# Two-layer modulated trunk with recurrent, mLSTM and latent-attention branches and MLP

A Trainium2 kernel in Tile, and a series of changes to it. Each change is traced through the code, then its result is given.

The activations stay in eight [128, 768] tiles `x`, and each of two layers runs a mixing part (LRU, mLSTM, latent attention), an output projection and an MLP in eight groups of four hidden chunks. The phases are Python generators; `weave` always advances the one with the least accumulated cost, which fixes the order in which instructions are traced, and the dependences and semaphores between engines follow from that order. Most matmuls run as three passes over high and low parts that the scalar and vector engines split, with sums in the PSUM tags `p2` (three slots) and `p1` (two). SBUF tiles rotate through tags such as `z`, `ls`, `aw`, `t` and `raw` with fixed slot counts. The six modulation vectors of a layer live in the constant tile `modv[l]`, filled by `mod_block` at the start and by `mod_vec` and `mod_dot` as `filler` beside other work.

## The inputs

The reference program's inputs, by name, type and shape:

~~~text
x: float32 [1, 512, 1024]
c: float32 [1, 1024]
ctx: float32 [1, 256, 1024]
c_ctx: float32 [1024]
w_mod: float32 [2, 1024, 6144]
b_mod: float32 [2, 6144]
w_in: float32 [2, 1024, 2000]
mla_g_q: float32 [2, 256]
mla_w_uq: float32 [2, 256, 768]
mla_g_kv: float32 [2, 128]
mla_w_ukv: float32 [2, 128, 1024]
ml_gate_bias: float32 [2, 16]
lru_conv_w: float32 [2, 4, 256]
lru_conv_b: float32 [2, 256]
lru_w_a: float32 [2, 2, 4, 64, 64]
lru_b_a: float32 [2, 2, 256]
lru_w_x: float32 [2, 2, 4, 64, 64]
lru_b_x: float32 [2, 2, 256]
lru_lam: float32 [2, 2, 256]
w_out: float32 [2, 1024, 1024]
w_ff1: float32 [2, 1024, 4096]
w_ff2: float32 [2, 4096, 1024]
final_g: float32 [1024]
~~~

## The kernel

This version passes the check below. Parts that the changes do not touch are left out, as marked.

~~~python
from contextlib import ExitStack
import numpy as np
import concourse.bass as bass
import concourse.tile as tile
from concourse import mybir
from concourse._compat import with_exitstack
F32 = mybir.dt.float32
F32R = mybir.dt.float32r
I32 = mybir.dt.int32
AF = mybir.ActivationFunctionType
OP = mybir.AluOpType
AX = mybir.AxisListType
PSUM = bass.MemoryType.PSUM
L = 2
D = 1024
NK = 8
SEQ = 512
CTX = 256
T = CTX + SEQ
NB = T // 128
NF = 32
FB = 4
NMR = 6
PACE = {"gates": (1.0, 0.79), "lru": (0.67, 0.86), "mod": (1.32, 0.0), "ml": (1.21, 0.73),
        "tail": (1.5, 1.05), "ybc": (3.0, 3.28), "att": (1.0, 0.91), "dot": (6.9, 0.0),
        "inter": (1.2, 1.2), "scores": (1.02, 1.2), "products": (1.0, 1.0), "outputs": (0.33, 0.39),
        "lru0": (0.75, 1.57), "gates0": (3.9, 3.0), "queries": (0.6, 1.0)}
EPS = 1e-6
H = 4
NOPE = 128
ROPE = 64
VD = 128
QR = 256
KVR = 128
SCALE = (NOPE + ROPE) ** -0.5
DH = 64
GRID_W = 64
NEG = -1e30
COL_CONVW, COL_CONVB, COL_BA, COL_BX = 0, 8, 10, 14
COL_GQ, COL_GKV, COL_GB, COL_BMOD = 18, 20, 21, 22
NCOL_L = 70
COL_FG = L * NCOL_L
COL_C = COL_FG + 8
NCOLS = COL_C + 16
CST_ID, CST_COS, CST_MASK, CST_SIN = 0, 128, 128 + SEQ, 384 + SEQ
NCST = 1408
NT, NRAW = 7, 4
TAGS = (["t"] * NT + ["lx", "ls"] + ["z"] * 3, ["t"] * NT + ["z"])
BOTH = [(0, CTX), (CTX, T)]
LAT = [(CTX, T)]
HALVES = [(CTX, CTX + SEQ // 2), (CTX + SEQ // 2, T)]
PO = 1024 - T
@with_exitstack
def trunk_kernel(ctx, tc, ins, out, dbg=None):
    nc = tc.nc
    dma = nc.sync.dma_start
    act = nc.scalar.activation
    V = nc.vector
    mm = nc.tensor.matmul
    const = ctx.enter_context(tc.tile_pool(name="const", bufs=1))
    wp = ctx.enter_context(tc.tile_pool(name="wp", bufs=3))
    sl = ctx.enter_context(tc.tile_pool(name="sl", bufs=1))
    sp = ctx.enter_context(tc.tile_pool(name="sp", bufs=2))
    pp = ctx.enter_context(tc.tile_pool(name="pp", bufs=1, space=PSUM))
    dp = ctx.enter_context(tc.tile_pool(name="dp", bufs=1, space=bass.MemoryType.DRAM))
    gdma = nc.gpsimd.dma_start
    SLOTS = {"u": 16, "z": 16, "lx": 4, "ls": 4, "aw": 3, "t": NT}
    SB = 3120
    NARROW = ("u", "aw", "t")
    def slot(tag, name, dt=F32, shape=None):
        return view(sl.tile([128, T if tag in NARROW else SB // 4], dt, tag=tag, bufs=SLOTS[tag], name=name), shape)
    def view(t, shape):
        if shape is None:
            return t[:, :T]
        n = int(np.prod(shape))
        names = "abcd"[:len(shape)]
        return t[:, :n].rearrange(f"p ({' '.join(names)}) -> p {' '.join(names)}",
                                  **{c: v for c, v in zip(names[1:], shape[1:])})
    def ps2(name="p2"):
        return pp.tile([128, 1024], F32, tag="p2", bufs=3, name=name)
    def ps1(name="p1"):
        return pp.tile([128, 512], F32, tag="p1", bufs=2, name=name)
    def dump(key, ap):
        if dbg is not None and key in dbg:
            dma(dbg[key], ap)
    ident = const.tile([128, 128], F32, name="ident")
    dma(ident, ins["cst"][:, CST_ID:CST_ID + 128])
    cols = const.tile([128, NCOLS], F32, name="cols")
    dma(cols, ins["cols"])
    x = [const.tile([128, T], F32, name=f"x{k}") for k in range(NK)]
    lams = const.tile([128, L, 4], F32, name="lams")
    ones = const.tile([128, 1], F32, name="ones")
    nc.any.memset(ones, 1.0)
    nhalf = const.tile([128, 24], F32, name="nhalf")
    nc.any.memset(nhalf, -0.5)
    fold = const.tile([128, 2], F32, name="fold")
    V.reduce_sum(fold, ident.rearrange("p (j r) -> p r j", j=4)[:, 0:2], axis=AX.X)
    def col(l, c):
        return cols[:, l * NCOL_L + c:l * NCOL_L + c + 1]
    def run(g):
        for _ in g:
            pass
    def chain(*gens):
        for g in gens:
            yield from g
    def until(cond):
        while not cond():
            yield 0.3
    def slow(g, f):
        for c in g:
            yield f * c
    def weave(*gens):
        at = [[0.0, i, g] for i, g in enumerate(gens)]
        while any(e[2] is not filler for e in at):
            e = min(at)
            c = next(e[2], None)
            if c is None:
                at.remove(e)
            else:
                e[0] += c
                yield c
    def split_raw(src, shape):
        raw = wp.tile(shape, F32, tag="raw", bufs=NRAW, name="raw")
        dma(raw, src)
        hi = wp.tile(shape, F32R, tag="whi", name="whi")
        lo = wp.tile(shape, F32R, tag="wlo", name="wlo")
        nc.scalar.copy(hi, raw)
        V.tensor_tensor(lo, raw, hi.bitcast(F32), op=OP.subtract)
        return hi, lo
    def split_act(src, a, b, tag, name, shape=None, tag2=None, after=None):
        hi = slot(tag, name + "h", F32R, shape)
        lo = slot(tag2 or tag, name + "l", F32R, shape)
        h, w = (hi[:, a:b], lo[:, a:b]) if shape is None else (hi, lo)
        i0 = nc.scalar.copy(h, src)
        i1 = V.tensor_tensor(w, src, h.bitcast(F32), op=OP.subtract)
        if after is not None:
            after["last"] = i0, i1
        return hi, lo
    PASSES = ((0, 0), (0, 1), (1, 0))
    def mm3(dst, w, r, first, last):
        for i, (a, b) in enumerate(PASSES):
            mm(dst, w[a], r[b], start=first and i == 0, stop=last and i == 2)
    def dense(ps, wk, rk, segs, M=128, po=PO):
        n = len(wk)
        for k in range(n):
            for i, (a, b) in enumerate(PASSES):
                for t0, t1 in segs:
                    mm(ps[:M, po + t0:po + t1], wk[k][a], rk[k][b][:, t0:t1],
                       start=(k == 0 and i == 0), stop=(k == n - 1 and i == 2))
            yield 1e-3 * (segs[-1][1] - segs[0][0]) * 1.3
    def rsqrt(v, n):
        y = sp.tile([128, 24], F32, tag="rsq", bufs=2, name="rsq")[:, :n]
        nc.gpsimd.tensor_tensor(y, v, nhalf[:, :n], op=OP.pow)
        return y
    class Norm:
        def __init__(self, segs, n, name):
            self.segs, self.n, self.name = segs, n, name
            self.acc = None
        def add(self, c, segs=None):
            a, e = (segs or self.segs)[0][0], (segs or self.segs)[-1][1]
            if self.acc is None:
                self.acc, self.has = slot("z", self.name + "acc"), set()
            if a not in self.has:
                self.has.add(a)
                act(self.acc[:, a:e], c[:, a:e], AF.Square)
            else:
                sq = slot("aw", self.name + "sq")
                act(sq[:, a:e], c[:, a:e], AF.Square)
                V.tensor_tensor(self.acc[:, a:e], self.acc[:, a:e], sq[:, a:e], op=OP.add)
        def columns(self, seg, out=None):
# ... lines 171 to 173 left out
            for i in range(nb):
                mm(ps[:, i:i + 1], self.acc[:, a + 128 * i:a + 128 * i + 128], ones, start=True, stop=True)
            v = sp.tile([128, 24], F32, tag="rsv", bufs=2, name="rsv")
            V.tensor_scalar(v[:, :nb], ps[:, :nb], 1.0 / self.n, EPS, op0=OP.mult, op1=OP.add)
            return ps, rsqrt(v[:, :nb], nb)
        def spread(self, seg, ps, y):
            for i in range((seg[1] - seg[0]) // 128):
                mm(ps[:, 128 * i:128 * i + 128], y[:, i:i + 1].to_broadcast([128, 128]), ident, start=True, stop=True)
            return ps[:, :seg[1] - seg[0]]
        def rinv(self, seg):
            return self.spread(seg, *self.columns(seg))
    cs = const.tile([128, NK, 32], F32, name="cs")
    nc.gpsimd.memset(cs, 0.0)
    act(cs[:, :, 0:2], cols[:, COL_C:COL_C + 16].rearrange("p (k r) -> p k r", r=2), AF.Silu)
    modv = [const.tile([128, 6, NK, 2], F32, name=f"mod{l}") for l in range(L)]
    def mod_vec(l, v, pace):
        ps = ps1("modp")
        for k in range(NK):
            w = wp.tile([128, D], F32, tag="raw", bufs=NRAW, name="modw")
            dma(w, ins["w_mod"][k * 128:(k + 1) * 128, v * D:(v + 1) * D])
            for j in range(4):
                mm(ps[32 * j:32 * j + 32, :256], cs[:, k, :], w[:, 256 * j:256 * j + 256],
                   start=(k == 0), stop=(k == NK - 1))
            if k < NK - 1:
                yield pace
        st = slot("t", "modst", shape=[256])
        V.tensor_copy(st, ps[:, :256])
        pt = ps1("modt")
        for hh in range(2):
            nc.tensor.transpose(pt[:, 128 * hh:128 * hh + 128], st[:, 128 * hh:128 * hh + 128], ident)
        b0 = l * NCOL_L + COL_BMOD + v * NK
        for hh in range(2):
            o = modv[l][:, v].rearrange("p (j e) r -> p e j r", e=2)[:, hh]
            i0 = pt[:, 128 * hh:128 * hh + 128].rearrange("p (j r) -> p j r", j=4)[:, :, 0:2]
            i1 = cols[:, b0:b0 + NK].rearrange("p (j e) -> p e j", e=2)[:, hh].unsqueeze(2).to_broadcast([128, 4, 2])
            V.tensor_tensor(o, i0, i1, op=OP.add)
        if v in (1, 4):
            V.tensor_scalar(modv[l][:, v], modv[l][:, v], 1.0, None, op0=OP.add)
        yield pace
    def mod_rows(rows):
        for r in range(2):
            for i in range(2):
                rows.append(slot("z", "cb", shape=[512]))
        for r in range(2):
            for i in range(2):
                raw = slot("aw", "crow", shape=[512])
                dma(raw, ins["crow"][r:r + 1, 512 * i:512 * i + 512].to_broadcast([128, 512]))
                act(rows[2 * r + i], raw, AF.Silu)
                yield 1.0
    def mod_dot(l, v, pace, rows):
        conds = range(1 if l == L - 1 and v > 1 else 2)
        n = len(conds)
        acc = sp.tile([128, NK, 2, 2], F32, tag="modacc", bufs=1, name="modacc")
        for m in range(NK):
            w = wp.tile([128, D], F32, tag="raw", bufs=NRAW, name="modw")
            dma(w, ins["w_modT"][6 * l + v - NMR, m])
            junk = slot("aw", "modjunk", shape=[512])
            for r in conds:
                for i in range(2):
                    V.scalar_tensor_tensor(junk, w[:, 512 * i:512 * i + 512], 1.0, rows[2 * r + i], op0=OP.mult, op1=OP.mult,
                                           accum_out=acc[:, m, i, r:r + 1])
            yield pace
        o = modv[l][:, v, :, 0:n]
        V.tensor_tensor(o, acc[:, :, 0, 0:n], acc[:, :, 1, 0:n], op=OP.add)
        b0 = l * NCOL_L + COL_BMOD + v * NK
        V.tensor_tensor(o, o, cols[:, b0:b0 + NK].unsqueeze(2).to_broadcast([128, NK, n]), op=OP.add)
        if v in (1, 4):
            V.tensor_scalar(o, o, 1.0, None, op0=OP.add)
        yield pace
    def mod_load(j, tags):
        ws = []
        for k in range(NK):
            ws.append(slot(next(tags), "modw", shape=[2, 256]))
            dma(ws[k], ins["w_mod"][128 * k:128 * k + 128].rearrange("p (v c) -> p v c", c=D)[:, 0:2, 256 * j:256 * j + 256])
        return ws
    def mod_block(j, ws):
        ps = ps1("modp")
        for k in range(NK):
            mm(ps[32 * (k % 4):32 * (k % 4) + 32], cs[:, k, :], ws[k], start=(k < 4), stop=(k >= 4))
        st = slot("t", "modst", shape=[2, 2, 128])
        V.tensor_copy(st, ps.rearrange("p (v h c) -> p v h c", v=2, h=2))
        pt = ps1("modt")
        for v in range(2):
            for h in range(2):
                o = 4 * v + 2 * h
                mm(pt[:, o:o + 2], st[:, v, h], fold, start=True, stop=True)
        b = cols[:, COL_BMOD:COL_BMOD + 2 * NK].rearrange("p (v m) -> p v m", v=2)[:, :, 2 * j:2 * j + 2]
        o = modv[0][:, 0:2, 2 * j:2 * j + 2]
        V.tensor_tensor(o, pt[:, 0:8].rearrange("p (v h r) -> p v h r", v=2, r=2),
                        b.unsqueeze(3).to_broadcast([128, 2, 2, 2]), op=OP.add)
        V.tensor_scalar(o[:, 1], o[:, 1], 1.0, None, op0=OP.add)
    def cond(seg):
        return 1 if seg[0] == 0 else 0
    def new_u():
        return [(slot("u", "uh", F32R), slot("u", "ul", F32R)) for _ in range(NK)]
    def modulate(l, v, s, rinv, chunks, u):
        r, Q = cond(s), slice(*s)
        for k in chunks:
            xn = slot("aw", "xn")
            scale, shift = [modv[l][:, v + i, k, r:r + 1] for i in (1, 0)]
            V.scalar_tensor_tensor(xn[:, Q], x[k][:, Q], scale, rinv, op0=OP.mult, op1=OP.mult)
            hi, lo = u[k]
            act(hi[:, Q], xn[:, Q], AF.Identity, bias=shift)
            V.scalar_tensor_tensor(lo[:, Q], xn[:, Q], shift, hi[:, Q].bitcast(F32), op0=OP.add, op1=OP.subtract)
    class Modulated:
        EARLY = 4
        def __init__(self, l, v, segs, norm):
            self.l, self.v, self.segs, self.norm = l, v, segs, norm
        def early(self):
            s = self.segs[0]
            self.u, self.rinv = new_u(), self.norm.rinv(s)
            yield
            for k in range(0, self.EARLY, 2):
                modulate(self.l, self.v, s, self.rinv, (k, k + 1), self.u)
                yield
        def finish(self, first):
            s, e = self.segs
            modulate(self.l, self.v, s, self.rinv, range(self.EARLY, NK), self.u)
            for k in range(NK):
                if k == 4:
                    y = self.norm.columns(e)
                if k == 6:
                    rinv = self.norm.spread(e, *y)
                    modulate(self.l, self.v, e, rinv, (0,), self.u)
                first.step(s, k)
            for k in range(NK):
                if k:
                    modulate(self.l, self.v, e, rinv, (k,), self.u)
                first.step(e, k)
                yield 2e-3 * (e[1] - e[0])
    class Output:
        def __init__(self, segs, norm):
            self.segs, self.norm = segs, norm
        def chunk(self, s, rinv, k):
            o = slot("u", "o")
            V.scalar_tensor_tensor(o[:, s[0]:s[1]], x[k][:, s[0]:s[1]], cols[:, COL_FG + k:COL_FG + k + 1],
                                   rinv, op0=OP.mult, op1=OP.mult)
            (dma, nc.scalar.dma_start)[k % 2](out[:, k, s[0] - CTX:s[1] - CTX], o[:, s[0]:s[1]])
        def early(self):
            s = self.segs[0]
            self.rinv, self.rest = self.norm.rinv(s), list(range(NK))
            yield
            while self.rest:
                self.chunk(s, self.rinv, self.rest.pop(0))
                yield
        def finish(self):
            s, e = self.segs
            y = self.norm.columns(e)
            for k in self.rest:
                self.chunk(s, self.rinv, k)
            rinv = self.norm.spread(e, *y)
            for k in range(NK):
                self.chunk(e, rinv, k)
    def gated_add(l, v, m, ps, segs, po=PO):
        for s in segs:
            r = cond(s)
            V.scalar_tensor_tensor(x[m][:, s[0]:s[1]], ps[:, po + s[0]:po + s[1]],
                                   modv[l][:, v, m, r:r + 1], x[m][:, s[0]:s[1]],
                                   op0=OP.mult, op1=OP.add)
    def wchunks(hl):
        return [(hl[0][:, k], hl[1][:, k]) for k in range(NK)]
    def out_proj(l, y, sweeps, norm, after):
        early = after.early()
# ... lines 337 to 348 left out
        def __init__(self, wks, rk, Ms):
            self.wks, self.rk, self.Ms = wks, rk, Ms
            self.ps = [ps2("first") for _ in wks]
        def step(self, s, k):
            for ps, wk, M in zip(self.ps, self.wks, self.Ms):
                for i, (a, b) in enumerate(PASSES):
                    mm(ps[:M, PO + s[0]:PO + s[1]], wk[k][a][:, :M], self.rk[k][b][:, s[0]:s[1]],
                       start=(k == 0 and i == 0), stop=(k == NK - 1 and i == 2))
    def in_chunk(l, u, c, segs, got, M=128):
        w = wchunks(split_raw(ins["w_inc"][l, c], [128, NK, 128]))
        ps = ps2("inp")
        yield from dense(ps, [(a[:, :M], b[:, :M]) for a, b in w], u, segs, M)
        got(ps)
    def in_gates(l, u, z):
# ... lines 363 to 371 left out
        else:
            raw, hi, lo = [[wp.tile([128, NK, 128], dt, tag=t, bufs=NRAW if t == "raw" else 3, name=t) for _ in range(3)]
                           for t, dt in (("raw", F32), ("whi", F32R), ("wlo", F32R))]
            def load(j):
                for c in range(3):
                    dma(raw[c][:, 2 * j:2 * j + 2], ins["w_inc"][l, c, :, 2 * j:2 * j + 2])
            def split(j):
                for c in range(3):
                    r, h, o = [t[c][:, 2 * j:2 * j + 2] for t in (raw, hi, lo)]
                    nc.scalar.copy(h, r)
                    nc.gpsimd.tensor_tensor(o, r, h.bitcast(F32), op=OP.subtract)
# ... lines 383 to 390 left out
    def in_kvq(l, u, z, t0):
        z["kt"] = [slot("z", "kt", shape=[NB, 128]) for _ in range(2)]
        z["vt"] = [slot("z", "vt", shape=[NB, 2, DH + 1]) for _ in range(2)]
        for t in z["vt"]:
            nc.any.memset(t[:, :, :, DH:DH + 1], 1.0)
        for half in range(2):
            ws = [split_raw(ins["w_inkv"][l, half, i], [128, 4, 256]) for i in range(2)]
            for b in range(NB):
                ps = ps2("kvp")
                for k in range(NK):
                    w = ws[k // 4]
                    bs = slice(128 * b, 128 * b + 128)
                    mm3(ps[:, :256], (u[k][0][:, bs], u[k][1][:, bs]),
                        (w[0][:, k % 4], w[1][:, k % 4]), k == 0, k == NK - 1)
                    if k % 2:
                        yield 0.66
                for p in range(2):
                    pv = ps[:, 128 * p:128 * p + 128]
                    if half == 0:
                        nc.scalar.copy(z["kt"][p][:, b], pv)
                    else:
                        nc.scalar.copy(z["vt"][p][:, b, :, 0:DH], pv.rearrange("p (h d) -> p h d", h=2))
        z["q"] = [slot("z", "mlq") for _ in range(2)]
        for c in range(2):
            yield from in_chunk(l, u, 3 + c, BOTH if t0 == 0 else LAT,
                                lambda ps: act(z["q"][c][:, t0:], ps[:, PO + t0:], AF.Copy, scale=DH ** -0.5))
    def in_mla(l, u, z, t0):
        lat = BOTH if t0 == 0 else LAT
        z["ckv"] = slot("z", "ckv")
        def got_kv(ps):
            nc.scalar.copy(z["ckv"], ps[:, PO:])
            norm = Norm(BOTH, KVR, "ckvn")
            norm.add(z["ckv"])
            for s in BOTH:
                V.scalar_tensor_tensor(z["ckv"][:, s[0]:s[1]], z["ckv"][:, s[0]:s[1]], col(l, COL_GKV), norm.rinv(s),
                                       op0=OP.mult, op1=OP.mult)
# ... lines 427 to 439 left out
        qs = sp.tile([128, 2, NB], F32, tag="qsc", bufs=1, name="qsc")
# ... lines 441 to 456 left out
            def got(ps):
                g = slot("aw", "gelu")
                act(g[:, t0:], ps[:, PO + t0:], AF.Gelu_apprx_tanh)
                V.tensor_tensor(z["gb"][c][:, t0:], z["gb"][c][:, t0:], g[:, t0:], op=OP.mult)
                dump(f"yC{c}.{l}", z["gb"][c])
            yield from in_chunk(l, u, 5 + c, lat, got)
    def lru(l, z, t0):
        wl = wp.tile([128, 2, 2, 2, 128], F32, tag="raw", bufs=NRAW, name="lruw")
        dma(wl, ins["w_lru"][l])
        lam = lams[:, l]
        t = sp.tile([128, 6, 4], F32, tag="lrus", bufs=1, name="lrus")
# ... lines 468 to 482 left out
        hb = sp.tile([128, 8], F32, tag="lrub", bufs=1, name="lrub")
# ... lines 484 to 546 left out
    R = 36
    def ml_gates(l, z):
        kg = z["kg"]
        def row(tag, name, init=False):
            t = slot(tag, name)[:R]
            if init:
                nc.any.memset(t, 0.0)
            return t
# ... lines 555 to 598 left out
        P = slice(0, 4)
        V.tensor_copy(w2[P, 0:128], r[P, 0:128])
        V.tensor_tensor(c3(w2[P, 128:]), c3(r[P, 128:]), bc(m[P, 127:T - 1:128], NB - 1), op=OP.add)
        P = slice(32, 36)
# ... lines 603 to 618 left out
        wold = sp.tile([128, 2, 2, NB], F32, tag="wold", bufs=1, name="wold")
# ... lines 620 to 629 left out
        rd = dp.tile([2, 4, T], F32, name=f"r{l}")
# ... lines 631 to 634 left out
    def mlstm(l, z, t0):
        b0 = t0 // 128
        r, colt, wold = z["r"], z["colt"], z["wold"]
        def ccol(i, off, d, h, b):
            c = off + 32 * d + h
            return colt[i][:, b, c:c + 1]
# ... lines 641 to 650 left out
        C = [view(t, [NB, 2, DH + 1]) for t in z["spare"][4:6]]
# ... lines 652 to 679 left out
        B = slice(b0, NB)
        sT, nd = {}, {}
        def weights(h, d, w):
            w["w"] = wT = slot("aw", "wT")
            gdma(wT[:, t0:], r[d, h:h + 1, t0:].to_broadcast([128, T - t0]))
            for b in range(b0, NB):
                V.scalar_tensor_tensor(wT[:, 128 * b:128 * b + 128], wT[:, 128 * b:128 * b + 128], ccol(0, 0, d, h, b),
                                       z["mask"][:, d], op0=OP.add, op1=OP.add)
            act(wT[:, t0:], wT[:, t0:], AF.Exp)
        def scores(h):
            p, hp = h // 2, slice(64 * (h % 2), 64 * (h % 2) + 64)
            sT[h] = ps2("sT")
            for b in range(b0, NB):
                bs = slice(128 * b, 128 * b + 128)
                mm(sT[h][:, PO + 128 * b:PO + 128 * b + 128], kT[p][hp, bs], z["q"][p][hp, bs], start=True, stop=True)
# ... lines 695 to 709 left out
        def products(h, d, w):
            p, j, wT = h // 2, h % 2, w["w"]
            w["pn"] = ps1("pn")
            for b in range(b0, NB):
                mm(w["pn"][:, 65 * b:65 * b + 65], wT[:, 128 * b:128 * b + 128], z["vt"][p][:, b, j], start=True, stop=True)
        def output(h, d, w):
# ... lines 716 to 718 left out
            den = sp.tile([128, NB, 1], F32, tag="den", bufs=2, name="den")
# ... lines 720 to 729 left out
        def finish(p):
            ms = sp.tile([128, NB, 2], F32, tag="hms", bufs=2, name="hms")
            sq = slot("aw", "hsq", shape=[NB, 2, DH])
            act(sq[:, B], hsum[p][:, B], AF.Square)
            V.reduce_sum(ms[:, B], sq[:, B], axis=AX.X)
            V.tensor_scalar(ms[:, B], ms[:, B], 4.0 / DH, 4.0 * EPS, op0=OP.mult, op1=OP.add)
            ri = rsqrt(ms[:, B].rearrange("p b h -> p (b h)"), nbl * 2).rearrange("p (b h) -> p b h", h=2)
            yield PACE["tail"][l]
            for j in range(2):
                V.tensor_tensor(hsum[p][:, B, j], hsum[p][:, B, j], ri[:, :, j:j + 1].to_broadcast([128, nbl, DH]),
                                op=OP.mult)
                yield 0.4
            yield from until(lambda: z["gates"] > p and (p == 0 or z["qk"]))
            pt = ps2("hT")
            for b in range(b0, NB):
                nc.tensor.transpose(pt[:, PO + 128 * b:PO + 128 * b + 128],
                                    hsum[p][:, b].rearrange("p h d -> p (h d)"), ident)
            V.scalar_tensor_tensor(z["o"][p][:, t0:], z["o"][p][:, t0:], 1.0, pt[:, PO + t0:], op0=OP.add, op1=OP.mult)
            dump(f"yB{p}.{l}", z["o"][p])
            yield 1.3
# ... lines 750 to 774 left out
    def wsl(w, a):
        return w[0][:, a:a + 128], w[1][:, a:a + 128]
# ... lines 777 to 784 left out
    def mla_queries(l, z, t0):
        lat = BOTH if t0 == 0 else LAT
        wn = wp.tile([128, H, QR], F32, tag="raw", bufs=NRAW, name="raw")
        dma(wn, ins["w_uqn"][l])
        wk = wp.tile([128, H, KVR], F32, tag="raw", bufs=NRAW, name="raw")
        dma(wk, ins["w_uk"][l])
        wc = [wp.tile([128, 2, H * KVR], F32R, tag=t, name=t) for t in ("whi", "wlo")]
# ... lines 792 to 815 left out
        def latent(h):
            ps = ps2("qkp")
            yield from dense(ps, [wsl((wc[0][:, c], wc[1][:, c]), KVR * h) for c in range(2)], z["cq"], lat)
            z["qk"].append(split_act(ps[:, PO + t0:], t0, T, "uuzz"[h], "qk", after=z))
        def tokens():
            pt = ps2("ckvT")
            for b in range(NB):
                nc.tensor.transpose(pt[:, PO + 128 * b:PO + 128 * b + 128], z["ckv"][:, 128 * b:128 * b + 128], ident)
            z["ckvT"] = split_act(pt[:, PO:], 0, T, "u", "ckvT")
            z["ckvn"] = split_act(z["ckv"], 0, T, "u", "ckv")
            yield 1.0
# ... lines 827 to 835 left out
    def attention(l, z, t0):
        lat = BOTH if t0 == 0 else LAT
        ckv, ckvT, kr = z["ckvn"], z["ckvT"], z["kr"]
        raw = wp.tile([128, 512], F32, tag="raw", bufs=NRAW, name="raw")
        dma(raw, ins["w_uv"][l])
        wuv = split_act(raw, 0, 512, "u", "wuv")
        z["yA"] = []
        def scores(b):
# ... lines 844 to 846 left out
            S = ps2("S")
            for i, (wa, ra) in enumerate(PASSES):
                for a, e in ks:
                    mm(S[:, PO + a:PO + e], z["qk"][h][wa][:, qs], ckv[ra][:, a:e], start=(i == 0), stop=False)
            for a, e in ks:
                mm(S[:, PO + a:PO + e], z["qr"][h][:, qs], kr[0][:, a:e], start=False, stop=False)
            for a, e in ks:
                mm(S[:, PO + a:PO + e], z["qr"][h][:, qs], kr[1][:, a:e], start=False, stop=True)
            Sv = S[:, PO:PO + nkey]
            mx = sp.tile([128, 4], F32, tag="mx", bufs=4, name="mx")
            V.reduce_max(mx[:, 0:1], Sv, axis=AX.X)
            V.tensor_tensor(mx[:, 1:2], mx[:, 0:1], z["qsc"][:, 1, qb:qb + 1], op=OP.mult)
            pr = slot("aw", "pr")
            act(pr[:, :nkey], Sv, AF.Exp, scale=z["qsc"][:, 0, qb:qb + 1], bias=mx[:, 1:2], accum_out=mx[:, 2:3])
            V.reciprocal(mx[:, 3:4], mx[:, 2:3])
            V.tensor_scalar(pr[:, :nkey], pr[:, :nkey], mx[:, 3:4], None, op0=OP.mult)
            b["pr"] = pr
        def transpose(b):
            nkb, qi, pr = b["nkey"] // 128, b["qi"], b["pr"]
            if qi == 0:
                b["g"]["pT"] = [(slot("lx", "pTh", F32R, [3, 256]), slot("ls", "pTl", F32R, [3, 256]))
                                for _ in range((nkb + 2) // 3)]
            pt = ps2("pT")
            for k in range(nkb):
                nc.tensor.transpose(pt[:, PO + 128 * k:PO + 128 * k + 128], pr[:, 128 * k:128 * k + 128], ident)
            ptv = pt[:, PO:PO + 128 * nkb].rearrange("p (b q) -> p b q", q=128)
            for i, (th, tl) in enumerate(b["g"]["pT"]):
                n = min(3, nkb - 3 * i)
                oh = th[:, :n, 128 * qi:128 * qi + 128]
                nc.scalar.copy(oh, ptv[:, 3 * i:3 * i + n])
                V.tensor_tensor(tl[:, :n, 128 * qi:128 * qi + 128], ptv[:, 3 * i:3 * i + n], oh.bitcast(F32),
                                op=OP.subtract)
        def values(b):
# ... lines 880 to 889 left out
            if b["last"]:
                ps = ps2("yA")
                run(dense(ps, [wsl(wuv, VD * b["h"])], [ol], lat))
                z["yA"].append(split_act(ps[:, PO + t0:], t0, T, "zuuz"[b["h"]], "yA"))
        blocks = []
        for h in range(H):
            head = {}
            for s0, s1 in lat:
                for g0 in range(s0, s1, 256):
                    g = {"g0": g0}
                    for qi in range(2):
                        q0 = g0 + 128 * qi
                        blocks.append({"h": h, "qs": slice(q0, q0 + 128),
                                       "nkey": CTX if s0 == 0 else T, "g": g, "qi": qi, "head": head,
                                       "last": q0 + 128 == T})
# ... lines 905 to 907 left out
                scores(blocks[i])
                yield 2.0 * blocks[i]["nkey"] / T
            yield from until(lambda: not z["spare"])
            if 0 <= i - 1 < n:
                transpose(blocks[i - 1])
                yield 1.2 * blocks[i - 1]["nkey"] / T
            if 0 <= i - 2 < n and blocks[i - 2]["qi"] == 1:
                values(blocks[i - 2])
                yield 1.9 * blocks[i - 2]["nkey"] / T + blocks[i - 2]["last"]
    def mlp(l, segs, sweeps, mod, norm, after):
        t0 = segs[0][0]
        u = mod.u
        def act2(i, ps):
            t = slot("aw", "hrelu")
            act(t[:, t0:], ps[:, PO + t0:], AF.Relu)
            act(t[:, t0:], t[:, t0:], AF.Square)
            hi = slot("z", "hh", F32R)
            lo = slot("lx" if i % 2 else "ls", "hl", F32R)
            V.tensor_copy(hi[:, t0:], t[:, t0:])
            V.tensor_tensor(lo[:, t0:], t[:, t0:], hi[:, t0:].bitcast(F32), op=OP.subtract)
            return hi, lo
        hN = (T - t0) // 2
        n1, n2 = slice(t0, t0 + hN), slice(t0 + hN, T)
        late = slice(t0, T)
        def first_group():
            first = First([wchunks(split_raw(ins["w_ff1c"][l, i], [128, NK, 128])) for i in range(3)], u, [128] * 3)
            yield from mod.finish(first)
            h[0] = [act2(i, ps) for i, ps in enumerate(first.ps)]
            w = wchunks(split_raw(ins["w_ff1c"][l, 3], [128, NK, 128]))
            ps = ps2("ff1")
            yield from dense(ps, w, u, segs)
            h[0].append(act2(3, ps))
        KH = NK // 2
        right = {}
        def combine(k, tags):
            sums = []
            for c in (k, KH + k):
                t = slot("aw", "usum")
                V.tensor_tensor(t[:, late], u[c][0][:, late].bitcast(F32), u[c][1][:, late].bitcast(F32), op=OP.add)
                sums.append(t)
            a, b = sums
            for o, i0, i1 in ((a[:, n1], a[:, n2], a[:, n1]), (a[:, n2], b[:, n2], a[:, n2]),
                              (b[:, n2], b[:, n2], a[:, n1]), (b[:, n1], b[:, n1], b[:, n2])):
                V.tensor_tensor(o, i0, i1, op=OP.subtract)
            def split(src, hl):
                nc.scalar.copy(hl[0], src)
                V.tensor_tensor(hl[1], src, hl[0].bitcast(F32), op=OP.subtract)
                return hl
            wide = [slot(next(tags), "t42", F32R) for _ in range(2)]
            split(b[:, late], [t[:, late] for t in wide])
            if t0 == 0:
                if k % 2 == 0:
                    right["t3"] = [slot(next(tags), "t3", F32R) for _ in range(2)]
                t3 = [t[:, hN * (k % 2):hN * (k % 2) + hN] for t in right["t3"]]
                t1 = [t[:, n2] for t in u[k]]
            else:
                t3, t1 = [t[:, 0:hN] for t in u[k]], [t[:, 0:hN] for t in u[KH + k]]
            split(a[:, n2], t3)
            right[k] = {"b11": [t[:, n1] for t in u[k]], "b21": [t[:, n1] for t in u[KH + k]],
                        "b22": [t[:, n2] for t in u[KH + k]], "t1": t1, "t2": [t[:, n2] for t in wide],
                        "t3": t3, "t4": [t[:, n1] for t in wide]}
            return lambda: split(a[:, n1], t1)
        class Halves:
            def __init__(self):
                self.n = 0
            def of(self, src):
                if self.n % 2 == 0:
                    self.hl = [wp.tile([128, 2, KH, 128], F32R, tag=t, name=t) for t in ("whi", "wlo")]
                hi, lo = [t[:, self.n % 2] for t in self.hl]
                self.n += 1
                nc.scalar.copy(hi, src)
                V.tensor_tensor(lo, src, hi.bitcast(F32), op=OP.subtract)
                return hi, lo
        halves = Halves()
        def pair(c):
            raws = []
            for i in range(2):
                raws.append(wp.tile([128, 2, KH, 128], F32, tag="raw", bufs=NRAW, name="raw"))
                dma(raws[i], ins["w_ff1c"][l, c + i].rearrange("p (h k) m -> p h k m", h=2))
            (a11, a12), (a21, a22) = [[r[:, 0], r[:, 1]] for r in raws]
            p, q = ps2("str"), ps1("strq")
            X, Y, Z = p[:, :hN], p[:, 512:512 + hN], q[:, :hN]
            def product(dst, w, name, first, last):
                hl = halves.of(w)
                for k in range(KH):
                    for i, (a, b) in enumerate(PASSES):
                        mm(dst, hl[a][:, k], right[k][name][b], start=first and k == 0 and i == 0,
                           stop=last and k == KH - 1 and i == 2, skip_group_check=True)
                return KH * 1.3e-3 * hN
            def squares(t, done):
                act(t[:, late], t[:, late], AF.Square)
                hi, lo = slot("z", "hh", F32R), slot("lx" if done % 2 else "ls", "hl", F32R)
                nc.scalar.copy(hi[:, late], t[:, late])
                V.tensor_tensor(lo[:, late], t[:, late], hi[:, late].bitcast(F32), op=OP.subtract)
                return hi, lo
            cost = product(X, a11, "b11", True, False)
            ta = slot("aw", "hrelu")
            nc.scalar.copy(ta[:, n1], X)
            yield cost
            cost = product(Y, a12, "b21", True, True)
            V.tensor_tensor(ta[:, n1], ta[:, n1], Y, op=OP.add)
            s3 = wp.tile([128, KH, 128], F32, tag="s3", bufs=1, name="s3")
# ... lines 1010 to 1018 left out
            cost = product(X, s3, "t3", False, False)
            tb = slot("aw", "hrelu")
            nc.scalar.copy(tb[:, n2], X)
            V.tensor_tensor(tb[:, n2], tb[:, n2], Z, op=OP.add)
# ... lines 1023 to 1052 left out
        def steps(g, n):
            for _ in range(n):
                yield next(g)
        def chunks(g, units, n):
            while len(units) < n and (c := next(g, None)) is not None:
                yield c
        h = {}
        tags = iter(TAGS[l])
        yield from first_group()
        h.update(enumerate(h.pop(0)))
        todo = [combine(k, tags) for k in range(KH)]
        for f in todo:
            f()
        G = NF // FB
        one = pair(FB)
        yield from steps(one, 4)
        for f in range(1, G):
# ... lines 1070 to 1074 left out
            if f < G - 1:
# ... lines 1076 to 1078 left out
                for i in range(3):
                    yield from chain(steps(one, 1), steps(two, 1))
                yield from steps(one, 1)
            else:
                yield from steps(two, 4)
                for i in range(3):
                    yield from chain(chunks(g, units, 4 + i), steps(two, 1))
                yield from chunks(g, units, NK + 1)
            for i in range(FB):
                del h[(f - 1) * FB + i]
        yield from down(G - 1, sweeps, None)
    tags = iter(["z"] * 13 + ["ls"] * 4 + ["lx"] * 2 + ["z"] * 13)
    norm = Norm([(0, T)], D, "n1")
    for k in range(NK):
        dma(x[k][:, :CTX], ins["ctxT"][:, k])
        dma(x[k][:, CTX:], ins["xT"][:, k])
        norm.add(x[k])
        mm(ps1("warm"), ident, x[k][:, :512], start=True, stop=True)
    filler = None
    for l in range(L):
        last = l == L - 1
# ... lines 1100 to 1103 left out
        if l == 0:
            modw = {0: mod_load(0, tags)}
            u = new_u()
            g = in_gates(l, u, z)
            first = next(g)
            z["load"](0)
            modw[1] = mod_load(1, tags)
            z["load"](1)
            rinv, ps = slot("z", "rinv"), ps2("nsp")
            norm.spread((0, T), ps[:, PO:], norm.columns((0, T))[1])
            nc.scalar.copy(rinv, ps[:, PO:])
            z["split"](0)
            mod_block(0, modw[0])
            for j in range(4):
                for s in BOTH:
                    modulate(l, 0, s, rinv[:, s[0]:s[1]], (2 * j, 2 * j + 1), u)
                if j < 2:
                    modw[j + 2] = mod_load(j + 2, tags)
                    z["load"](j + 2)
                for i, (k, s) in enumerate((k, s) for k in (2 * j, 2 * j + 1) for s in BOTH):
                    if j < 3 and i == 1:
                        z["split"](j + 1)
                        mod_block(j + 1, modw[j + 1])
                    first.step(s, k)
            dma(lams, ins["lams"])
        else:
            u = after.u
            g = in_gates(l, u, z)
            run(after.finish(next(g)))
        run(g)
        ca, cb = slot("t", "cst"), slot("t", "cst", shape=[SEQ])
        dma(ca, ins["cst"][:, CST_COS:CST_COS + T])
        dma(cb, ins["cst"][:, CST_SIN:CST_SIN + SEQ])
        z["cos"], z["mask"], z["sin"] = ca[:, 0:SEQ], ca[:, SEQ:].rearrange("p (d t) -> p d t", d=2), cb
        filler = chain(*[mod_vec(0, v, PACE["mod"][0]) for v in range(2, 6)]) if l == 0 else None
        side = [filler] if filler else []
        run(weave(in_kvq(l, u, z, t0), slow(ml_gates(l, z), PACE["gates"][l]), slow(lru(l, z, t0), PACE["lru"][l]), *side))
        run(chain(*side))
        def ybc():
            y = [split_act(t[:, t0:], t0, T, tg, "yBC") for t, tg in zip(z["o"] + z["gb"], "zzzz")]
            for mp in range(NK // 2):
                with tc.issue_after(z["last"][0].ins), tc.issue_after(z["last"][1].ins):
                    w = split_raw(ins["w_outc"][l, 1, mp], [128, 2, 4, 128])
                for mi in range(2):
                    for s in segs:
                        ps = ps1("outp")
                        yield from dense(ps, [(w[0][:, mi, j], w[1][:, mi, j]) for j in range(4)], y, [s], po=-s[0])
                        gated_add(l, 2, 2 * mp + mi, ps, [s], po=-s[0])
        run(weave(chain(in_mla(l, u, z, t0), in_outgates(l, u, z, t0), slow(mla_queries(l, z, t0), PACE["queries"][l]),
                        slow(attention(l, z, t0), PACE["att"][l])),
                  chain(slow(mlstm(l, z, t0), PACE["ml"][l]), until(lambda: "yA" in z), slow(ybc(), PACE["ybc"][l]))))
        spans = [s for sw in sweeps for s in sw]
        norm = Norm(segs, D, "n2")
        mod = Modulated(l, 3, spans, norm)
        run(out_proj(l, z["yA"], sweeps, norm, mod))
        dump(f"xmid{l}", x[0])
        norm = Norm(segs, D, "n1")
        after = Output(spans, norm) if last else Modulated(l + 1, 0, spans, norm)
        if l == 0:
            rows = []
            filler = chain(mod_rows(rows), *[mod_dot(1, v, PACE["dot"][0], rows) for v in range(6)])
        else:
            filler = None
        side = [filler] if filler else []
        run(weave(mlp(l, segs, sweeps, mod, norm, after), *([filler] if filler else [])))
        run(filler or ())
        dump(f"xend{l}", x[0])
    after.finish()
def _layout(i):
    f = np.float32
    A = np.ascontiguousarray
    a = {}
    a["xT"] = A(i["x"][0].T.reshape(NK, 128, SEQ).transpose(1, 0, 2))
    a["ctxT"] = A(i["ctx"][0].T.reshape(NK, 128, CTX).transpose(1, 0, 2))
    wm = i["w_mod"].reshape(L, D, 6, D)
    a["w_mod"] = A(wm[0, :, :NMR].reshape(D, NMR * D))
    a["w_modT"] = A(wm.transpose(0, 2, 3, 1).reshape(L * 6, NK, 128, D)[NMR:])
    w = i["w_in"]
    cq, ckv, kr = w[:, :, :256], w[:, :, 256:384], w[:, :, 384:448]
# ... lines 1183 to 1193 left out
    uq = i["mla_w_uq"].reshape(L, 2, 128, H, NOPE + ROPE)
    rows = lambda w: w.reshape(L, 2, 128, -1).transpose(0, 2, 1, 3).reshape(L, 128, -1)
    a["w_uqn"] = A(uq[..., :NOPE].reshape(L, QR, H, NOPE).transpose(0, 3, 2, 1))
    ukv = i["mla_w_ukv"].reshape(L, KVR, H, NOPE + VD)
# ... lines 1198 to 1200 left out
    us = np.concatenate([ur[..., ROPE // 2:], ur[..., :ROPE // 2]], axis=-1)
    a["w_uqr"] = A(np.concatenate([rows(ur), rows(us)], axis=-1))
    a["w_uv"] = A(ukv[..., NOPE:]).reshape(L, KVR, H * VD)
    wl = np.zeros((L, 128, 2, 2, 2, 128), f)
    for gi, nm in enumerate(("lru_w_a", "lru_w_x")):
        for d in range(2):
            for b in range(4):
# ... lines 1208 to 1234 left out
    k[:, CST_COS:CST_COS + SEQ] = np.tile(co, (4, 1))
# ... lines 1236 to 1239 left out
    a["cst"] = k
    return a
def kernel(**inputs):
    import concourse.bacc as bacc
# ... lines 1244 to 1246 left out
    aps = {k: nc.dram_tensor(f"in_{k}", v.shape, mybir.dt.from_np(v.dtype), kind="ExternalInput").ap()
           for k, v in arrays.items()}
    out = nc.dram_tensor("out_T", (128, NK, SEQ), F32, kind="ExternalOutput").ap()
# ... lines 1250 to 1255 left out
~~~

## The check

Each version is built for the chip and then run in the instruction-level simulator with its race detector on. The run must end, and the outputs must be finite and agree with the reference within bounds. A version can fail by a data race (a PSUM bank conflict among them), a semaphore race, a deadlock, NaN or inf, wrong values, a read of memory that it has not written, or a refusal by the build. The simulator fills memory that was never written with NaN and refuses most reads of bytes that still belong to an earlier tile. Tile gives a tile its slot at its first write; tiles of one tag take their slots in the order in which the code first writes them, while other ready work may be reordered; a deadlock over slots is found when the kernel is built.

## Change 1, to the kernel above

~~~diff
--- before.py
+++ after.py
@@ -1135,7 +1135,7 @@
         dma(ca, ins["cst"][:, CST_COS:CST_COS + T])
         dma(cb, ins["cst"][:, CST_SIN:CST_SIN + SEQ])
         z["cos"], z["mask"], z["sin"] = ca[:, 0:SEQ], ca[:, SEQ:].rearrange("p (d t) -> p d t", d=2), cb
-        filler = chain(*[mod_vec(0, v, PACE["mod"][0]) for v in range(2, 6)]) if l == 0 else None
+        filler = chain(*[mod_vec(0, v, PACE["mod"][0]) for v in range(2, 5)]) if l == 0 else None
         side = [filler] if filler else []
         run(weave(in_kvq(l, u, z, t0), slow(ml_gates(l, z), PACE["gates"][l]), slow(lru(l, z, t0), PACE["lru"][l]), *side))
         run(chain(*side))
~~~

The list of `mod_vec` calls chained into layer 0's `filler` ends at `v` = 4 where it ended at 5, and `NMR` and the later `mod_dot` calls stay as they are. Two things are to be checked: whether the `raw`, `t` and `p1` slots still rotate without a stall beside the shorter filler, and whether every column of `modv[0]` that layer 0 reads is written before that read.

Each `mod_vec` takes eight `modw` tiles from the four `raw` slots, one `modst` from `t`, and `modp` and `modt` from `p1`. All of them are read only by matmuls, copies, transposes and adds of the same call. Dropping one vector removes eight `raw`, one `t` and two `p1` requests and leaves the remaining ones with the same readers; `run(chain(*side))` still drains the filler. The rotation holds.

`modv[0]` has 6 × 8 × 2 = 96 columns, and `const.tile` fills none of them. `mod_block` writes vectors 0 and 1, the filler now writes 2, 3 and 4, and every `mod_dot(1, v, PACE["dot"][0], rows)` writes `modv[1]`.

On the reading side `modulate` takes 0 and 1 for the mixing part and 3 and 4 through `Modulated(l, 3, spans, norm)`, and `ybc` passes 2 to `gated_add`. The sixth, 5, is the gate with which the MLP's projection enters `x`, read as `modv[l][:, v, m, r:r + 1]`. Its 16 columns have no writer left, so layer 0's MLP multiplies by memory that was never written.

Verdict: it reads memory that it has not written, or goes out of bounds.

Result: the version read memory that it had not written, or went out of bounds.

~~~text
RuntimeError: Attempt to read data for sbuf tensor mod0_94 (id: 21) accessed memory that's uninitialized
~~~

## Change 2, to the kernel above

~~~diff
--- before.py
+++ after.py
@@ -20,9 +20,9 @@
 NB = T // 128
 NF = 32
 FB = 4
-NMR = 6
-PACE = {"gates": (1.0, 0.79), "lru": (0.67, 0.86), "mod": (1.32, 0.0), "ml": (1.21, 0.73),
-        "tail": (1.5, 1.05), "ybc": (3.0, 3.28), "att": (1.0, 0.91), "dot": (6.9, 0.0),
+NMR = 5
+PACE = {"gates": (1.0, 0.79), "lru": (0.67, 0.86), "mod": (1.76, 0.0), "ml": (1.21, 0.73),
+        "tail": (1.5, 1.05), "ybc": (3.0, 3.28), "att": (1.0, 0.91), "dot5": (5.58, 0.0), "dot": (7.44, 0.0),
         "inter": (1.2, 1.2), "scores": (1.02, 1.2), "products": (1.0, 1.0), "outputs": (0.33, 0.39),
         "lru0": (0.75, 1.57), "gates0": (3.9, 3.0), "queries": (0.6, 1.0)}
 EPS = 1e-6
@@ -917,12 +917,12 @@
     def mlp(l, segs, sweeps, mod, norm, after):
         t0 = segs[0][0]
         u = mod.u
-        def act2(i, ps):
+        def act2(f, ps):
             t = slot("aw", "hrelu")
             act(t[:, t0:], ps[:, PO + t0:], AF.Relu)
             act(t[:, t0:], t[:, t0:], AF.Square)
             hi = slot("z", "hh", F32R)
-            lo = slot("lx" if i % 2 else "ls", "hl", F32R)
+            lo = slot("lx" if f % 2 else "ls", "hl", F32R)
             V.tensor_copy(hi[:, t0:], t[:, t0:])
             V.tensor_tensor(lo[:, t0:], t[:, t0:], hi[:, t0:].bitcast(F32), op=OP.subtract)
             return hi, lo
@@ -932,11 +932,11 @@
         def first_group():
             first = First([wchunks(split_raw(ins["w_ff1c"][l, i], [128, NK, 128])) for i in range(3)], u, [128] * 3)
             yield from mod.finish(first)
-            h[0] = [act2(i, ps) for i, ps in enumerate(first.ps)]
+            h[0] = [act2(0, ps) for ps in first.ps]
             w = wchunks(split_raw(ins["w_ff1c"][l, 3], [128, NK, 128]))
             ps = ps2("ff1")
             yield from dense(ps, w, u, segs)
-            h[0].append(act2(3, ps))
+            h[0].append(act2(0, ps))
         KH = NK // 2
         right = {}
         def combine(k, tags):
@@ -1135,7 +1135,7 @@
         dma(ca, ins["cst"][:, CST_COS:CST_COS + T])
         dma(cb, ins["cst"][:, CST_SIN:CST_SIN + SEQ])
         z["cos"], z["mask"], z["sin"] = ca[:, 0:SEQ], ca[:, SEQ:].rearrange("p (d t) -> p d t", d=2), cb
-        filler = chain(*[mod_vec(0, v, PACE["mod"][0]) for v in range(2, 6)]) if l == 0 else None
+        filler = chain(*[mod_vec(0, v, PACE["mod"][0]) for v in range(2, 5)]) if l == 0 else None
         side = [filler] if filler else []
         run(weave(in_kvq(l, u, z, t0), slow(ml_gates(l, z), PACE["gates"][l]), slow(lru(l, z, t0), PACE["lru"][l]), *side))
         run(chain(*side))
@@ -1161,7 +1161,7 @@
         after = Output(spans, norm) if last else Modulated(l + 1, 0, spans, norm)
         if l == 0:
             rows = []
-            filler = chain(mod_rows(rows), *[mod_dot(1, v, PACE["dot"][0], rows) for v in range(6)])
+            filler = chain(mod_rows(rows), mod_dot(0, 5, PACE["dot5"][0], rows), *[mod_dot(1, v, PACE["dot"][0], rows) for v in range(6)])
         else:
             filler = None
         side = [filler] if filler else []
~~~

Layer 0's modulation vector 5 moves from `mod_vec` to a `mod_dot` in the MLP's filler, paces change, and `act2` picks the tag of `lo` by a group number, 0 in all four calls. Two things are to be checked: whether `modv[0][:, 5]` is written before the layer 0 MLP's gated add reads it, and whether the `ls` slots cover `first_group` and `combine` together.

`mod_dot(0, 5, PACE["dot5"][0], rows)` writes `modv[0][:, 5]` at cost 4 + 8 × 5.58 = 48.6. The MLP enters `for f in range(1, G)` below 12.3 + 8.0 + 8.0 = 28.3; 4.0 for one chunk later, still below 48.6, group 0's first add reads it. That is a fault, but one for the simulator; slots are allotted earlier, in the build.

`act2(0, ps)` puts all four `lo` tiles in `ls`: 4 of 4 slots. `combine` draws its tags in turn. Seven `t` and the `lx` go to `combine(0)`, `combine(1)` and the wide pair of `combine(2)`, whose `t3` then draws `ls` and `z`. It waits for an `hl`.

So `combine(2)` keeps its `a`, and `combine(3)`, whose `z` pair must follow that `t3` low half, keeps `a` and `b`: 3 of 3 `aw`. `ta` and `modjunk` get no slot, `modw` tiles and tiles of `pair` fill `raw`, and the weights of group 0's projection, which would release the `hl`, cannot load.

Verdict: it deadlocks.

Result: the version deadlocked.

~~~text
DeadlockException: Deadlock detected!
Tile t3_4436 (needed by I-4438, InstTensorCopy from kernel.py::953) is waiting for a slot of tag 'ls' of pool 'sl' (bufs=4); all of that tag's slots are held by hl_4301, hl_4308, hl_4315, hl_4391.
Tile cst_8987 (needed by I-8989, InstDMACopy from kernel.py::1135) is waiting for a slot of tag 't' of pool 'sl' (bufs=7); all of that tag's slots are held by t3_4406, t3_4407, t42_4402, t42_4403, t42_4418, t42_4419, t42_4432.
Tile hrelu_4484 (needed by I-4485, InstTensorCopy from kernel.py::1005) is waiting for a slot of tag 'aw' of pool 'sl' (bufs=3); all of that tag's slots are held by usum_4424, usum_4440, usum_4442.
[cut]
~~~

## Change 3, to the kernel above

~~~diff
--- before.py
+++ after.py
@@ -20,9 +20,9 @@
 NB = T // 128
 NF = 32
 FB = 4
-NMR = 6
-PACE = {"gates": (1.0, 0.79), "lru": (0.67, 0.86), "mod": (1.32, 0.0), "ml": (1.21, 0.73),
-        "tail": (1.5, 1.05), "ybc": (3.0, 3.28), "att": (1.0, 0.91), "dot": (6.9, 0.0),
+NMR = 5
+PACE = {"gates": (1.0, 0.79), "lru": (0.67, 0.86), "mod": (1.76, 0.0), "ml": (1.21, 0.73),
+        "tail": (1.5, 1.05), "ybc": (3.0, 3.28), "att": (1.0, 0.91), "dot5": (5.58, 0.0), "dot": (7.44, 0.0),
         "inter": (1.2, 1.2), "scores": (1.02, 1.2), "products": (1.0, 1.0), "outputs": (0.33, 0.39),
         "lru0": (0.75, 1.57), "gates0": (3.9, 3.0), "queries": (0.6, 1.0)}
 EPS = 1e-6
@@ -1135,7 +1135,7 @@
         dma(ca, ins["cst"][:, CST_COS:CST_COS + T])
         dma(cb, ins["cst"][:, CST_SIN:CST_SIN + SEQ])
         z["cos"], z["mask"], z["sin"] = ca[:, 0:SEQ], ca[:, SEQ:].rearrange("p (d t) -> p d t", d=2), cb
-        filler = chain(*[mod_vec(0, v, PACE["mod"][0]) for v in range(2, 6)]) if l == 0 else None
+        filler = chain(*[mod_vec(0, v, PACE["mod"][0]) for v in range(2, 5)]) if l == 0 else None
         side = [filler] if filler else []
         run(weave(in_kvq(l, u, z, t0), slow(ml_gates(l, z), PACE["gates"][l]), slow(lru(l, z, t0), PACE["lru"][l]), *side))
         run(chain(*side))
@@ -1161,7 +1161,7 @@
         after = Output(spans, norm) if last else Modulated(l + 1, 0, spans, norm)
         if l == 0:
             rows = []
-            filler = chain(mod_rows(rows), *[mod_dot(1, v, PACE["dot"][0], rows) for v in range(6)])
+            filler = chain(mod_rows(rows), mod_dot(0, 5, PACE["dot5"][0], rows), *[mod_dot(1, v, PACE["dot"][0], rows) for v in range(6)])
         else:
             filler = None
         side = [filler] if filler else []
~~~

Layer 0's modulation vector 5 moves from `mod_vec` to a `mod_dot` at the head of the layer 0 MLP's filler, with `NMR` at 5 and new paces. Two things are to be checked: whether `mod_dot` finds each vector's rows in `w_modT` at `6 * l + v - NMR`, and whether `modv[0][:, 5]` is written in the woven order before the MLP's gated add reads it.

`_layout` slices `w_modT` from `[NMR:]`, so with `NMR = 5` it holds 12 - 5 = 7 vectors, and `w_mod` keeps 0 to 4 for `mod_block` and `mod_vec`. `6 * l + v - NMR` is 0 for layer 0's vector 5 and 1 to 6 for layer 1. The rows are found.

The filler spends four `yield 1.0` in `mod_rows` and eight `yield pace` of 5.58 before `mod_dot` writes `o`: 48.64. The MLP enters `for f in range(1, G)` after less than 12.3 in `mod.finish`, 8.0 in `dense` and four steps of `KH * 1.3e-3 * hN` = 2.0: below 28.3.

Group 0 is projected in the first trip, ahead of the seven pair steps before `del h[(f - 1) * FB + i]`. Eight chunks of 768 fp32 values are 24 KiB a partition, and PSUM has 16, so `gated_add` empties them chunk by chunk. Behind one chunk's 4.0, the first add still falls below 32.3. It is traced ahead of the write and reads an empty `modv[0][:, 5]`.

Verdict: it reads memory that it has not written, or goes out of bounds.

Result: the version read memory that it had not written, or went out of bounds.

~~~text
RuntimeError: Attempt to read data for sbuf tensor mod0_94 (id: 21) accessed memory that's uninitialized
~~~

## Change 4, to the kernel above

~~~diff
--- before.py
+++ after.py
@@ -188,16 +188,19 @@
     modv = [const.tile([128, 6, NK, 2], F32, name=f"mod{l}") for l in range(L)]
     def mod_vec(l, v, pace):
         ps = ps1("modp")
-        for k in range(NK):
-            w = wp.tile([128, D], F32, tag="raw", bufs=NRAW, name="modw")
-            dma(w, ins["w_mod"][k * 128:(k + 1) * 128, v * D:(v + 1) * D])
-            for j in range(4):
-                mm(ps[32 * j:32 * j + 32, :256], cs[:, k, :], w[:, 256 * j:256 * j + 256],
-                   start=(k == 0), stop=(k == NK - 1))
-            if k < NK - 1:
-                yield pace
-        st = slot("t", "modst", shape=[256])
+        for k in range(0, NK, 2):
+            ws = []
+            for i in range(2):
+                ws.append(wp.tile([128, D], F32, tag="raw", bufs=NRAW, name="modw"))
+                dma(ws[i], ins["w_mod"][(k + i) * 128:(k + i + 1) * 128, v * D:(v + 1) * D])
+            for i, w in enumerate(ws):
+                for j in range(4):
+                    mm(ps[32 * j:32 * j + 32, :256], cs[:, k + i, :], w[:, 256 * j:256 * j + 256],
+                       start=(k + i == 0), stop=(k + i == NK - 1))
+            yield pace
+        st = slot("aw", "modst", shape=[256])
         V.tensor_copy(st, ps[:, :256])
+        yield pace
         pt = ps1("modt")
         for hh in range(2):
             nc.tensor.transpose(pt[:, 128 * hh:128 * hh + 128], st[:, 128 * hh:128 * hh + 128], ident)
@@ -250,7 +253,9 @@
         ps = ps1("modp")
         for k in range(NK):
             mm(ps[32 * (k % 4):32 * (k % 4) + 32], cs[:, k, :], ws[k], start=(k < 4), stop=(k >= 4))
-        st = slot("t", "modst", shape=[2, 2, 128])
+            if k == 3:
+                yield
+        st = slot("aw", "modst", shape=[2, 2, 128])
         V.tensor_copy(st, ps.rearrange("p (v h c) -> p v h c", v=2, h=2))
         pt = ps1("modt")
         for v in range(2):
~~~

`mod_vec` loads its weights in pairs and yields at new points, `modst` moves from tag `t` to `aw`, and `mod_block` gains a `yield` after its fourth matmul. Two things are to be checked: whether the three `aw` slots admit `modst` held across a yield beside the woven generators, and whether `mod_block`'s body runs to its end at both call sites before `modulate` reads `modv[0][:, 0:2]`.

`modst` in `mod_vec` takes one of three `aw` slots at `V.tensor_copy(st, ps[:, :256])`. One `yield pace` later its last readers, two `nc.tensor.transpose` calls, need `ident` and a `p1` tile and no second `aw` tile. The other generators keep two `aw` slots meanwhile, and this place does not decide.

The new `yield` stands in the body of `mod_block`, which makes the whole function a generator. Both call sites, `mod_block(0, modw[0])` and `mod_block(j + 1, modw[j + 1])`, are bare calls: each builds a generator object and drops it, with no `run` or `next` around it. None of the four calls issues its matmuls, its copy or the adds into `o = modv[0][:, 0:2, 2 * j:2 * j + 2]`.

No other line fills these vectors: `mod_vec` covers 2 to 5 and is traced later, `mod_dot` is called for layer 1, and `const.tile` writes nothing. The first `modulate` of layer 0, on the segment (0, 256), takes `scale` from `modv[0][:, 1, 0, 1:2]` for its `V.scalar_tensor_tensor`, a column that no instruction has written.

Verdict: it reads memory that it has not written, or goes out of bounds.

Result: the version read memory that it had not written, or went out of bounds.

~~~text
RuntimeError: Attempt to read data for sbuf tensor mod0_94 (id: 21) accessed memory that's uninitialized
~~~

## Change 5, to the kernel above

~~~diff
--- before.py
+++ after.py
@@ -20,9 +20,9 @@
 NB = T // 128
 NF = 32
 FB = 4
-NMR = 6
-PACE = {"gates": (1.0, 0.79), "lru": (0.67, 0.86), "mod": (1.32, 0.0), "ml": (1.21, 0.73),
-        "tail": (1.5, 1.05), "ybc": (3.0, 3.28), "att": (1.0, 0.91), "dot": (6.9, 0.0),
+NMR = 5
+PACE = {"gates": (1.0, 0.79), "lru": (0.67, 0.86), "mod": (1.76, 0.0), "ml": (1.21, 0.73),
+        "tail": (1.5, 1.05), "ybc": (3.0, 3.28), "att": (1.0, 0.91), "dot5": (5.58, 0.0), "dot": (7.44, 0.0),
         "inter": (1.2, 1.2), "scores": (1.02, 1.2), "products": (1.0, 1.0), "outputs": (0.33, 0.39),
         "lru0": (0.75, 1.57), "gates0": (3.9, 3.0), "queries": (0.6, 1.0)}
 EPS = 1e-6
@@ -917,12 +917,12 @@
     def mlp(l, segs, sweeps, mod, norm, after):
         t0 = segs[0][0]
         u = mod.u
-        def act2(i, ps):
+        def act2(f, ps):
             t = slot("aw", "hrelu")
             act(t[:, t0:], ps[:, PO + t0:], AF.Relu)
             act(t[:, t0:], t[:, t0:], AF.Square)
             hi = slot("z", "hh", F32R)
-            lo = slot("lx" if i % 2 else "ls", "hl", F32R)
+            lo = slot("lx" if f % 2 else "ls", "hl", F32R)
             V.tensor_copy(hi[:, t0:], t[:, t0:])
             V.tensor_tensor(lo[:, t0:], t[:, t0:], hi[:, t0:].bitcast(F32), op=OP.subtract)
             return hi, lo
@@ -932,11 +932,11 @@
         def first_group():
             first = First([wchunks(split_raw(ins["w_ff1c"][l, i], [128, NK, 128])) for i in range(3)], u, [128] * 3)
             yield from mod.finish(first)
-            h[0] = [act2(i, ps) for i, ps in enumerate(first.ps)]
+            h[0] = [act2(0, ps) for ps in first.ps]
             w = wchunks(split_raw(ins["w_ff1c"][l, 3], [128, NK, 128]))
             ps = ps2("ff1")
             yield from dense(ps, w, u, segs)
-            h[0].append(act2(3, ps))
+            h[0].append(act2(0, ps))
         KH = NK // 2
         right = {}
         def combine(k, tags):
@@ -1135,7 +1135,7 @@
         dma(ca, ins["cst"][:, CST_COS:CST_COS + T])
         dma(cb, ins["cst"][:, CST_SIN:CST_SIN + SEQ])
         z["cos"], z["mask"], z["sin"] = ca[:, 0:SEQ], ca[:, SEQ:].rearrange("p (d t) -> p d t", d=2), cb
-        filler = chain(*[mod_vec(0, v, PACE["mod"][0]) for v in range(2, 6)]) if l == 0 else None
+        filler = chain(*[mod_vec(0, v, PACE["mod"][0]) for v in range(2, 5)]) if l == 0 else None
         side = [filler] if filler else []
         run(weave(in_kvq(l, u, z, t0), slow(ml_gates(l, z), PACE["gates"][l]), slow(lru(l, z, t0), PACE["lru"][l]), *side))
         run(chain(*side))
~~~

`NMR` becomes 5, paces change, layer 0's `mod_vec` filler ends at `v` = 4, and `act2` picks the tag of `lo` by a group number, 0 in all four calls. Two things are to be checked: whether the four `ls` slots cover `first_group` and `combine` together, and whether `modv[0][:, 5]` is written before the layer 0 MLP's gated add reads it.

`act2` is called four times with 0, so `"lx" if f % 2 else "ls"` gives `ls` each time and the group holds 4 of 4 slots. `combine` then takes `TAGS[0]` in turn: four `t` for `combine(0)`, two for `combine(1)`, and `t`, `lx`, `ls`, `z` for `combine(2)`. The `ls` goes to the high half of `t3`, which has to wait for an `hl`.

Its low half, in `z`, is computed from the high half, and the `z` pair of `combine(3)` is written behind it. So `a` of `combine(2)` and `a` and `b` of `combine(3)` hold 3 of 3 `aw`. `ta` in `pair(FB)` and `modjunk` wait; `modw` tiles and pair tiles hold 4 of 4 `raw`. The projection of group 0 would release the `hl`, but its weights need `raw`. The circle is closed.

At the second place `mod_vec` stops at 4 and `mod_dot` runs only for layer 1, so `modv[0][:, 5]` has no writer. That fault needs a simulated read; the slot deadlock comes first, in the build.

Verdict: it deadlocks.

Result: the version deadlocked.

~~~text
DeadlockException: Deadlock detected!
Tile t3_4429 (needed by I-4431, InstTensorCopy from kernel.py::953) is waiting for a slot of tag 'ls' of pool 'sl' (bufs=4); all of that tag's slots are held by hl_4301, hl_4308, hl_4315, hl_4384.
Tile cst_8928 (needed by I-8930, InstDMACopy from kernel.py::1135) is waiting for a slot of tag 't' of pool 'sl' (bufs=7); all of that tag's slots are held by t3_4399, t3_4400, t42_4395, t42_4396, t42_4411, t42_4412, t42_4425.
Tile hrelu_4477 (needed by I-4478, InstTensorCopy from kernel.py::1005) is waiting for a slot of tag 'aw' of pool 'sl' (bufs=3); all of that tag's slots are held by usum_4417, usum_4433, usum_4435.
[cut]
~~~
